# A change to a kernel

A Trainium2 kernel in raw Bass. Each change is traced through the code before it is run; then its result is given, and at the end why.

## The inputs

From the reference program:

~~~python
D_MODEL = 1024
BATCH = 1
SEQ = 512
DEPTH = 1
CHUNK = 64
POOL_WIDTH = D_MODEL // 2
POOL_GROUPS = 4
POOL_GROUP_DIM = POOL_WIDTH // POOL_GROUPS
POOL_WINDOWS = (2, 4, 8, 16)
CONV_WIDTH = D_MODEL // 2
CONV_K = 31
D_FF = 4 * D_MODEL
IN_COLS = POOL_WIDTH + 2 * CONV_WIDTH + 2 * D_MODEL
EPS = 1e-6
DEPTH_2 = 2
N_A_LAYERS = DEPTH_2 // 2
N_B_LAYERS = DEPTH_2 - N_A_LAYERS
A_HEADS = 8
A_DK = 128
A_DV = 128
A_CONV = 4
A_CHUNK = 64
A_QK = A_HEADS * A_DK
A_V = A_HEADS * A_DV
A_IN = 2 * A_QK + 2 * A_V + 2 * A_HEADS
B_HEADS = 16
B_KV_HEADS = 4
B_GROUP = B_HEADS // B_KV_HEADS
B_DH = 64
B_WINDOW = 128
B_BLOCK = 128
FFN_DIM = 2816
FFN_CONV = 3
_drawn_inputs = setup_inputs
def setup_inputs(seed=0):
    out = dict(first_inputs(seed))
    for name, value in second_inputs(seed + 1).items():
        if name != "x":
            out[name + "_2"] = value
    return out
def setup_inputs(seed=0):
    import zlib
    import numpy as np
    out = dict(_drawn_inputs(seed))
    spreads = {}
    factors = {'conv_ln_b': 5.376,
     'a_onorm_2': 3.128,
     'kv_norm_2': 4.917,
     'kv_b_2': 5.575,
     'b_norm_2': 8.0,
     'b_b_q_2': 8.0,
     'b_b_o_2': 14.699,
     'f_conv_b_2': 4.492,
     'b_sinks_2': 8.0}
    for name, (base, spread) in spreads.items():
        noise = np.random.default_rng([zlib.crc32(name.encode()), seed]).standard_normal(out[name].shape)
        drawn = base * np.exp(spread * noise) if base else spread * noise
        out[name] = __import__('jax').numpy.asarray(drawn.astype(out[name].dtype))
    for name, factor in factors.items():
        out[name] = (out[name] * factor).astype(out[name].dtype)
    return out
~~~

## The kernel

This version passes the check below. Parts that the changes do not touch are left out, as marked.

~~~python
from contextlib import ExitStack
import numpy as np
import concourse.bass as bass
from concourse import mybir
from concourse.alu_op_type import AluOpType as ALU
ACT = mybir.ActivationFunctionType
F32 = mybir.dt.float32
F32R = mybir.dt.float32r
P = 128
T = 512
NCH = T // P
HT = T // 2
D = 1024
KT = D // P
EPS = 1e-6
CONV_K = 31
# ... lines 17 to 19 left out
SLOTS = 4
# ... lines 21 to 38 left out
U_END = U_FFN1 + sum(2 * g + 8 for g in MID_GROUPS)
_cols = {}
_n = 0
for _name, _width in (
    ("mix_pre", KT), ("mix_post", KT), ("mlp_pre", KT), ("mlp_post", KT), ("a_norm", KT), ("kv_norm", KT),
# ... lines 44 to 47 left out
):
    _cols[_name] = (_n, _width)
    _n += _width
NPAR = _n
# ... lines 52 to 61 left out
def build(nc, io):
    with ExitStack() as ctx:
# ... lines 64 to 68 left out
        so_far = {"one": 0, "sq": 0, "ss": 0, "hi": 0, "row": 0, "half": 0, "added": 0}
        for tag, squared, split in (("n0", 8, 8), ("ln", 4, 4), ("post0", 8, 0), ("n1", 8, 8), ("post1", 8, 0),
                                    ("na", 8, 8), ("nf0", 8, 8), ("kv", 8, 8), ("bn", 0, 8), ("n_f1", 8, 8),
                                    ("fin", 8, 0)):
            NORMS[tag] = dict(so_far)
            NORMS[tag]["R"] = so_far.get("R", 0)
            so_far["one"] += (squared > 0) + (tag in POST)
            so_far["row"] += (squared > 0 and tag != "n1") + (tag in POST)
            so_far["sq"] += squared + (tag in POST)
            so_far["half"] += tag in POST
            so_far["added"] += tag in POST and tag != "post0"
            so_far["ss"] += max(squared - (2 if tag in POST else 1), 0)
            so_far["hi"] += split
            so_far["R"] = NORMS[tag]["R"] + (tag in ("n0", "na", "nf0", "kv", "n_f1")) \
# ... lines 83 to 90 stand in the diff
            if tag in ("f0", "f1") and kind in FFN_STEPS:
                return "ffn_" + kind, FFN_STEPS[kind] if tag == "f1" else 0
            return name, 0
        def S(name):
            name = shared(name)[0]
            if name not in sems:
                sems[name] = ctx.enter_context(nc.semaphore(name))
            return sems[name]
        X = sb("X", KT * T)
        pairA = (sb("A_hi", KT * T, F32R), sb("A_lo", KT * T, F32R))
        pairB = (sb("B_hi", KT * T, F32R), sb("B_lo", KT * T, F32R))
        Y = sb("Y", KT * T)
        raw = sb("w_raw", SLOTS * 1024)
        w_hi = sb("w_hi", SLOTS * 1024, F32R)
        w_lo = sb("w_lo", SLOTS * 1024, F32R)
        par = sb("par", NPAR)
# ... lines 107 to 119 left out
        ps = [ctx.enter_context(nc.psum_tensor(f"ps{b}", [P, 512], F32)) for b in range(8)]
        def par_col(name, k=0):
            c = _cols[name][0] + k
            return par[:, c:c + 1] if isinstance(c, int) else par[:, bass.ds(c, 1)]
        def tile(buf, m, n=1):
            return buf[:, m * T:(m + n) * T] if isinstance(m, int) else buf[:, bass.ds(m * T, n * T)]
# ... lines 126 to 158 left out
        def count(name, n):
            return n + CREDIT.get(name, 0) + shared(name)[1]
        def credit(eng, *names):
            for name in names:
                eng.sem_inc(S(name), CREDIT[name])
# ... lines 164 to 166 left out
        def split_hi(act, r, s):
            act.wait_ge(S(f"raw_in{s}"), 16 * (r + 1))
            act.wait_ge(S(f"unit_done{s}"), count(f"unit_done{s}", r))
            c = slice(s * 1024, (s + 1) * 1024)
            nc.scalar.activation(w_hi[:, c], raw[:, c], ACT.Copy).then_inc(S(f"w_hi{s}"), 1)
        def split_lo(dve, r, s):
            dve.wait_ge(S(f"w_hi{s}"), count(f"w_hi{s}", r + 1))
            c = slice(s * 1024, (s + 1) * 1024)
            nc.vector.tensor_tensor(w_lo[:, c], raw[:, c], w_hi[:, c].bitcast(F32), ALU.subtract)\
                .then_inc(S(f"w_lo{s}"), 1)
        def split_lo_half(dve, r, s, part):
            if part == 0:
                dve.wait_ge(S(f"w_hi{s}"), count(f"w_hi{s}", r + 1))
            c = slice(s * 1024 + part * 512, s * 1024 + (part + 1) * 512)
            last = nc.vector.tensor_tensor(w_lo[:, c], raw[:, c], w_hi[:, c].bitcast(F32), ALU.subtract)
            if part:
                last.then_inc(S(f"w_lo{s}"), 1)
        def split_lo_pool(pool, r, s):
            pool.wait_ge(S(f"w_hi{s}"), count(f"w_hi{s}", r + 1))
            c = slice(s * 1024, (s + 1) * 1024)
            nc.gpsimd.tensor_tensor(w_lo[:, c], raw[:, c], w_hi[:, c].bitcast(F32), ALU.subtract)\
                .then_inc(S(f"w_lo{s}"), 1)
        def ahead(eng, split, r, k):
            split(eng, r + (k + LEAD) // SLOTS, (k + LEAD) % SLOTS)
        def unit_wait(pe, r, s):
            pe.wait_ge(S(f"w_hi{s}"), count(f"w_hi{s}", r + 1))
            pe.wait_ge(S(f"w_lo{s}"), count(f"w_lo{s}", r + 1))
            pe.wait_ge(S(f"evac{(s + 2) % SLOTS}"), count(f"evac{(s + 2) % SLOTS}", r + 1 if s >= 2 else r))
        def blocks(pe, bank, s, pair, first, n, at=0, wait=None):
            for k in range(n):
                if wait:
                    wait(k)
# ... lines 199 to 204 left out
        def part_blocks(pe, bank, s, pair, first, end, total=KT, wait=None):
            for k in range(first, end):
                if wait:
                    wait(k)
                c = slice(s * 1024 + k * P, s * 1024 + (k + 1) * P)
                hi, lo = tile(pair[0], k), tile(pair[1], k)
                pe.matmul(ps[bank][:], w_hi[:, c], hi, start=k == 0, stop=False)
                pe.matmul(ps[bank][:], w_hi[:, c], lo, start=False, stop=False)
                last = pe.matmul(ps[bank][:], w_lo[:, c], hi, start=False, stop=k == total - 1)
            return last
        def two_units(pe, r, pair, wait, late, n=KT):
            for s in range(2):
                unit_wait(pe, r, s)
                part_blocks(pe, s, s, pair, 0, n - late, n, wait)
            for s in range(2):
                part_blocks(pe, s, s, pair, n - late, n, n, wait).then_inc(S(f"unit_done{s}"), 1)
        def open_bank(s, spare):
            return s if s < 2 else spare + s - 2
        def open_segment(pe, r, s, pair, first, end, wait, spare):
            if first == 0:
                pe.wait_ge(S(f"w_hi{s}"), count(f"w_hi{s}", r + 1))
                pe.wait_ge(S(f"w_lo{s}"), count(f"w_lo{s}", r + 1))
                if s < 2:
                    pe.wait_ge(S(f"evac{s + 2}"), count(f"evac{s + 2}", r))
            last = part_blocks(pe, open_bank(s, spare), s, pair, first, end, KT, wait)
            if end == KT:
                last.then_inc(S(f"unit_done{s}"), 1)
        def open_hi(pe, r, s, pair, k, spare):
            if k == 0:
                pe.wait_ge(S(f"w_hi{s}"), count(f"w_hi{s}", r + 1))
                pe.wait_ge(S(f"w_lo{s}"), count(f"w_lo{s}", r + 1))
                if s < 2:
                    pe.wait_ge(S(f"evac{s + 2}"), count(f"evac{s + 2}", r))
            c = slice(s * 1024 + k * P, s * 1024 + (k + 1) * P)
            out = ps[open_bank(s, spare)][:]
            pe.matmul(out, w_hi[:, c], tile(pair[0], k), start=k == 0, stop=False)
            pe.matmul(out, w_lo[:, c], tile(pair[0], k), start=False, stop=False)
        def open_lo(pe, s, pair, k, spare):
            c = slice(s * 1024 + k * P, s * 1024 + (k + 1) * P)
            last = pe.matmul(ps[open_bank(s, spare)][:], w_hi[:, c], tile(pair[1], k), start=False, stop=k == KT - 1)
            if k == KT - 1:
                last.then_inc(S(f"unit_done{s}"), 1)
        def open_row(pe, tag):
# ... lines 248 to 271 stand in the diff
                pe.wait_ge(S(tag + "_hi"), count(tag + "_hi", k + 1))
                for s in range(3):
                    open_hi(pe, r, s, pair, k, spare)
                pe.wait_ge(S(tag + "_lo"), count(tag + "_lo", k + 1))
                for s in range(3):
                    open_lo(pe, s, pair, k, spare)
            token_sums(pe, tag, KT, 2)
            open_segment(pe, r, 3, pair, 0, KT, wait, spare)
        def open_late(pe, r, pair, tag, spare, late=2):
            wait = pair_wait(tag)(pe)
            for s in range(3):
                open_segment(pe, r, s, pair, 0, KT - late, wait, spare)
            token_sums(pe, tag, KT, 2)
            for s in range(3):
                open_segment(pe, r, s, pair, KT - late, KT, wait, spare)
            open_row(pe, tag)
            open_segment(pe, r, 3, pair, 0, KT, wait, spare)
        def unit_after_opening(pe, r, s, pair):
            pe.wait_ge(S(f"w_hi{s}"), count(f"w_hi{s}", r + 1))
            pe.wait_ge(S(f"w_lo{s}"), count(f"w_lo{s}", r + 1))
            pe.wait_ge(S(f"evac{s}"), count(f"evac{s}", r))
            blocks(pe, s % 2, s, pair, 0, KT).then_inc(S(f"unit_done{s}"), 1)
        def unit(pe, r, s, pair, n=KT, wait=None):
            unit_wait(pe, r, s)
            blocks(pe, s % 2, s, pair, 0, n, wait=wait).then_inc(S(f"unit_done{s}"), 1)
# ... lines 297 to 343 stand in the diff
                nc.scalar.activation(part_of(R, side), part_of(ps[POST_BANKS[post][2][side]], side), ACT.Copy)                    .then_inc(S(post + "_R"), 1)
            for m in range(KT):
                if m == 0:
                    act.wait_ge(S(xtag), count(xtag, 1))
                    nc.scalar.activation(part_of(tile(pair[0], 0), 0), part_of(tile(X, 0), 0), ACT.Copy,
                                         scale=par_col(g, 0))
                    row_copy(0)
                    act.wait_ge(S(xtag), count(xtag, 3))
                    nc.scalar.activation(part_of(tile(pair[0], 0), 1), part_of(tile(X, 0), 1), ACT.Copy,
                                         scale=par_col(g, 0)).then_inc(S(tag + "_hi"), 1)
                    row_copy(1)
                else:
                    act.wait_ge(S(xtag), count(xtag, m + 3))
                    nc.scalar.activation(tile(pair[0], m), tile(X, m), ACT.Copy, scale=par_col(g, m))\
                        .then_inc(S(tag + "_hi"), 1)
                square(act, tag, m, tile(X, m))
        def square(act, tag, m, src, scale=1.0):
            if m > 1:
                act.wait_ge(S(tag + "_ss"), count(tag + "_ss", max(1, m - 2)))
            nc.scalar.activation(tile(SQ, m % 2), src, ACT.Square, scale=scale).then_inc(S(tag + "_sq"), 1)
        def part_of(ap, side):
            return ap[:, side * HT:(side + 1) * HT]
        def square_part(act, tag, side, src, scale=1.0):
            if side == 0:
                act.wait_ge(S(tag + "_ss"), count(tag + "_ss", KT - 3))
            nc.scalar.activation(part_of(tile(SQ, (KT - 1) % 2), side), src, ACT.Square, scale=scale)\
                .then_inc(S(tag + "_sq"), 1)
        def norm_lo(dve, tag, g, pair, m):
            dve.wait_ge(S(tag + "_hi"), count(tag + "_hi", m + 1))
            nc.vector.scalar_tensor_tensor(out=tile(pair[1], m), in0=tile(X, m), scalar=par_col(g, m),
                                           in1=tile(pair[0], m).bitcast(F32), op0=ALU.mult, op1=ALU.subtract)\
                .then_inc(S(tag + "_lo"), 1)
# ... lines 376 to 393 left out
        def token_sums(pe, tag, n, bank):
            pe.wait_ge(S(tag + "_ss"), count(tag + "_ss", n - 1))
            for c in range(NCH):
                last = pe.matmul(ps[bank][:, c:c + 1], SS[:, c * P:(c + 1) * P], ones[:, 0:1],
                                 start=c == 0, stop=c == NCH - 1)
            last.then_inc(S(tag + "_sum"), 1)
# ... lines 400 to 421 left out
        def side_blocks(pe, bank, pair, side, first, end, n):
            s = SLOTS - 1
            for k in range(first, end):
                c = slice(s * 1024 + k * P, s * 1024 + (k + 1) * P)
                hi, lo = part_of(tile(pair[0], k), side), part_of(tile(pair[1], k), side)
                out = part_of(ps[bank[side]], side)
                pe.matmul(out, w_hi[:, c], hi, start=k == 0, stop=False)
                pe.matmul(out, w_hi[:, c], lo, start=False, stop=False)
                last = pe.matmul(out, w_lo[:, c], hi, start=False, stop=k == n - 1)
# ... lines 431 to 433 left out
        def last_unit(pe, pair, tag, n=KT):
# ... lines 435 to 441 left out
            side_blocks(pe, out, pair, 1, n // 2, n, n).then_inc(S(f"unit_done{SLOTS - 1}"), 1)
# ... lines 443 to 453 left out
            spread(pe, tok[:, NCH:2 * NCH], rows[1], range(2, NCH)).then_inc(S(tag + "_row"), 1)
        def norm_row(act, tag, bank=2):
            act.wait_ge(S(tag + "_row"), count(tag + "_row", 1))
            nc.scalar.activation(R[:], ps[bank + 1][:], ACT.Copy).then_inc(S(tag + "_R"), 1)
        def pair_wait(tag):
            def wait(pe):
                def at(k):
                    pe.wait_ge(S(tag + "_hi"), count(tag + "_hi", k + 1))
                    pe.wait_ge(S(tag + "_lo"), count(tag + "_lo", k + 1))
# ... lines 463 to 469 stand in the diff
            nonlocal yo
            yo += n
            assert yo <= KT * T
            return Y[:, yo - n:yo]
        AU = [carve(T + APAD + 1) for _ in range(2)]
        AC = [carve(T) for _ in range(2)]
        AT = [carve(T) for _ in range(2)]
        KQ = carve(2 * T)
# ... lines 478 to 506 left out
        PER = dict(d_c0=3, d_tap=9, d_th=4, d_qkv=3, d_gate=1, d_sq=8, d_tr=2, d_trv=1, d_gb=16,
# ... lines 508 to 557 left out
        def delta_pe(pe, h, more):
            at = head_count(h)
            r = rnd(U_DELTA, h + 1)
            def out_part(s, first, end):
                if first == 0:
                    pe.wait_ge(S(f"w_hi{s}"), count(f"w_hi{s}", rnd(U_AOUT, 0) + 1))
                    pe.wait_ge(S(f"w_lo{s}"), count(f"w_lo{s}", rnd(U_AOUT, 0) + 1))
                    if s < 2:
                        pe.wait_ge(S(f"evac{s + 2}"), count(f"evac{s + 2}", rnd(U_AOUT, 0)))
                if first < KT - 1:
                    part_blocks(pe, open_bank(s, 4), s, pairB, first, min(end, KT - 1), wait=o_wait(pe))
            def part(s, first, n):
# ... lines 570 to 576 left out
                if first + n == KT:
                    last.then_inc(S(f"unit_done{s}"), 1)
# ... lines 579 to 707 left out
        def conv_c0(act, h, k):
            act.wait_ge(S(f"evac{k}"), count(f"evac{k}", rnd(U_DELTA, h) + 1))
            nc.scalar.activation(AC[k % 2], AU[k % 2][:, APAD:APAD + T], ACT.Copy,
                                 scale=half[:, bass.ds(8 + (k * 8 + h) * 4 + 3, 1)]).then_inc(S("d_c0"), 1)
# ... lines 712 to 722 left out
        def token_squares(act, at, name, ready, n, bank, sums, squares):
            act.wait_ge(S(ready), at(ready, n))
# ... lines 725 to 739 left out
        def token_scale(act, name, out, bank, scale):
            for c in range(NCH):
                nc.scalar.activation(chunk(out, c), chunk(ps[bank], c), ACT.Copy, scale=scale(c)).then_inc(S(name), 1)
        def delta_act(act, h, more):
# ... lines 744 to 759 left out
            for l in range(1, 6):
                for i in range(2):
                    n = 2 * (l - 1) + i + 1
                    act.wait_ge(S("d_ttr"), at("d_ttr", n))
                    if l < 5:
                        a.activation(pair64(TTC, i), ps[6 + i][:, 0:P], ACT.Copy).then_inc(S("d_ttc"), 1)
                    else:
                        for b in range(2):
                            half_ = slice(64 * b, 64 * b + 64)
                            a.activation(two(TTF[:, 2 * i * P:2 * (i + 1) * P])[half_, :, half_],
                                         two(ps[6 + i][:, 0:P])[half_], ACT.Copy).then_inc(S("d_ttc"), 1)
# ... lines 771 to 800 left out
            a.activation(tile(pairB[0], h), O2, ACT.Copy).then_inc(S("o_hi"), 1)
# ... lines 802 to 837 left out
        def delta_dve(dve, h, more):
# ... lines 839 to 848 left out
            for c in range(NCH):
# ... lines 850 to 855 left out
                if c % 2:
# ... lines 857 to 864 left out
                    v.tensor_tensor(two(pair64(TTC, i)), twice(ident64), x, ALU.subtract).then_inc(S("d_tt"), 1)
# ... lines 866 to 876 left out
            for l in range(1, 7):
# ... lines 878 to 896 left out
                for i in range(2):
                    dve.wait_ge(S("d_pt"), at("d_pt", 2 * l - 1 + i))
                    if l < 6:
                        t = columns(pair64(TC, i), l, 0)
                        v.tensor_tensor(t, t, columns(ps[6 + i][:, 0:P], l, 0), ALU.subtract).then_inc(S("d_tt"), 1)
# ... lines 902 to 977 left out
        def residual_act(act, base, tag, g, pair, end=False, opened=False, led=0):
            for i in range(2):
                for k in range(SLOTS):
# ... lines 981 to 995 left out
                    if g:
                        nc.scalar.activation(tile(pair[0], m), tile(X, m), ACT.Copy, scale=par_col(g, m))\
                            .then_inc(S(tag + "_hi"), 1)
                    square(act, tag, m, tile(X, m))
        def residual_dve(dve, base, tag, g, pair, bias=None, end=False, opened=False, led=0, banks=(0, 1, 0, 1)):
# ... lines 1001 to 1027 left out
        def hidden_rounds(eng, base, first, n, one_round, opened=1):
# ... lines 1029 to 1034 left out
        def hidden_segment(pe, r, s, pair, first, end, n, wait=None, fresh=False):
# ... lines 1036 to 1057 left out
        def ffn_pe(pe, L, base, inpair, mid, ntag, end=False):
# ... lines 1059 to 1073 left out
        def ffn_act(act, L, base, mid, ntag, next_tag, next_g, next_pair, end=False):
            t = f"f{L}"
            for up, down, first, n in ffn_bases(base):
                def one_round(i, begin):
                    for k in range(SLOTS):
# ... lines 1079 to 1101 left out
                        else:
                            act.wait_ge(S(t + "_prod"), count(t + "_prod", q + 1))
                            nc.scalar.activation(tile(mid[0], 2 * i + k // 2), PR[k // 2], ACT.Copy)\
                                .then_inc(S(t + "_hi"), 1)
# ... lines 1106 to 1112 left out
        def ffn_dve(dve, L, base, mid, ntag, next_tag, next_g, next_pair, end=False):
# ... lines 1114 to 1116 left out
            v.tensor_scalar(half[:, 104:170], par[:, c:c + 66], 0.5, None, ALU.mult).then_inc(S(t + "_half"), 1)
            v.tensor_scalar(half[:, 170:192], par[:, b:b + 22], 0.5, None, ALU.mult).then_inc(S(t + "_half"), 1)
# ... lines 1119 to 1126 left out
            for up, down, first, n in ffn_bases(base):
                def one_round(i, begin):
                    for k in range(SLOTS):
# ... lines 1130 to 1151 left out
                        if side:
                            dve.wait_ge(S(t + "_gate"), count(t + "_gate", q + 1))
                            dve.wait_ge(S(t + "_tap"), count(t + "_tap", 4 * q + 4))
                            if not begin:
                                dve.wait_ge(S(t + "_lo"), count(t + "_lo", q - 1))
# ... lines 1157 to 1169 left out
        def ffn_pool(pool, L, base, mid):
            t = f"f{L}"
            for up, down, first, n in ffn_bases(base):
                with pool.Fori(0, n // 2) as i:
                    for j in range(2):
                        pool.wait_ge(S(t + "_hi"), count(t + "_hi", first + 2 * i + j + 1))
                        nc.gpsimd.tensor_tensor(tile(mid[1], 2 * i + j), PR[j],
                                                    tile(mid[0], 2 * i + j).bitcast(F32), ALU.subtract)\
                                                        .then_inc(S(t + "_lo"), 1)
# ... lines 1179 to 1235 left out
        def attention_pe(pe):
# ... lines 1237 to 1246 left out
            def weights_wait(r, s):
                pe.wait_ge(S(f"w_hi{s}"), count(f"w_hi{s}", r + 1))
                pe.wait_ge(S(f"w_lo{s}"), count(f"w_lo{s}", r + 1))
            def part(m, first, end):
                s = m % SLOTS
                if m < KT:
# ... lines 1253 to 1262 left out
                    if end == KT:
                        last.then_inc(S(f"unit_done{s}"), 1)
                else:
# ... lines 1266 to 1271 left out
                    part_blocks(pe, s, s, pairA, first, end, wait=wait_o)
# ... lines 1273 to 1292 left out
            for s in range(3):
                part_blocks(pe, s, s, pairA, KT - 2, KT, wait=wait_o).then_inc(S(f"unit_done{s}"), 1)
            part(KT + 3, 0, KT - 2)
            part_blocks(pe, 3, 3, pairA, KT - 2, KT, wait=wait_o).then_inc(S("unit_done3"), 1)
            for s in range(SLOTS):
                weights_wait(rnd(U_BO, 1), s)
                pe.wait_ge(S(f"evac{s}"), count(f"evac{s}", rnd(U_BO, 1)))
                blocks(pe, s, s, pairA, 0, KT).then_inc(S(f"unit_done{s}"), 1)
        def attention_act(act):
# ... lines 1302 to 1310 left out
            for m in range(2):
                act.wait_ge(S("v_tr"), count("v_tr", m + 1))
                a.activation(VA_T[m], ps[4 + m][:], ACT.Copy).then_inc(S("v_t"), 1)
# ... lines 1314 to 1335 left out
            for t in range(KT):
# ... lines 1337 to 1343 left out
                a.activation(tile(pairA[0], t), ps[VBANK][:], ACT.Copy).then_inc(S("t_hi"), 1)
            residual_act(act, U_BO, "n_f1", "f_norm1", pairB, led=2)
        def attention_dve(dve):
# ... lines 1347 to 1369 left out
            def q_tile(t):
# ... lines 1371 to 1375 left out
                v.tensor_scalar(QT[t % 2], AW, par_col("b_q", t), 0.125, ALU.add, ALU.mult).then_inc(S("q_t"), 1)
# ... lines 1377 to 1385 left out
            def maxima(t, e):
# ... lines 1387 to 1389 left out
                v.tensor_reduce(mx, sc3(t, e), mybir.AxisListType.X, ALU.max).then_inc(S("s_mx"), 1)
# ... lines 1391 to 1440 left out
        def second_block_pe(pe):
# ... lines 1442 to 1458 left out
            open_segment(pe, rnd(U_DELTA, 0), 2, pairA, 0, 3, wait_na, 4)
# ... lines 1460 to 1463 left out
            open_segment(pe, rnd(U_DELTA, 0), 2, pairA, 3, 6, wait_na, 4)
            open_row(pe, "na")
            open_segment(pe, rnd(U_DELTA, 0), 2, pairA, 6, KT, wait_na, 4)
            open_segment(pe, rnd(U_DELTA, 0), 3, pairA, 0, KT, wait_na, 4)
# ... lines 1468 to 1482 left out
            part_blocks(pe, 0, 0, pairA, 4, KT).then_inc(S("unit_done0"), 1)
# ... lines 1484 to 1488 left out
            for s in range(SLOTS):
                part_blocks(pe, open_bank(s, 4), s, pairB, KT - 1, KT, wait=o_wait(pe)).then_inc(S(f"unit_done{s}"), 1)
# ... lines 1491 to 1496 left out
        def second_block_act(act):
            a = nc.scalar
            act.wait_ge(S("row_in"), 32)
            a.activation(TW[0], tailw, ACT.Copy).then_inc(S("pw_hi"), 1)
# ... lines 1501 to 1508 left out
            a.activation(Z2, Z1, ACT.Exp, scale=-1.0).then_inc(S("g_act"), 1)
            a.activation(BETA, BETA, ACT.Tanh, scale=0.5).then_inc(S("g_act"), 1)
# ... lines 1511 to 1518 left out
            a.activation(DT, ps[2][:], ACT.Copy).then_inc(S("d_gb"), 16)
            a.activation(EGC, ps[6][:, 64:64 + HC], ACT.Exp).then_inc(S("g_done"), 1)
            a.activation(EGL, ps[6][:, 128:128 + HC], ACT.Exp).then_inc(S("g_done"), 1)
            a.activation(NGC, ps[6][:, 64:64 + HC], ACT.Copy, scale=-1.0).then_inc(S("g_done"), 1)
            a.activation(GROW[0:HC, :], ps[7][0:HC, 0:P], ACT.Copy).then_inc(S("g_act"), 1)
            act.wait_ge(S("g_act"), count("g_act", 5))
            act.dma_start(gc_rows.rearrange("h (c t) -> (h c) t", c=NCH), GROW[0:HC, :]).then_inc(S("gc_out"), 16)
# ... lines 1526 to 1534 left out
            act.wait_ge(S("gc_out"), count("gc_out", 16))
# ... lines 1536 to 1542 left out
        def second_block_dve(dve):
# ... lines 1544 to 1610 left out
            last_tile = tile(X, KT - 1)
# ... lines 1612 to 1622 left out
            for side in range(2):
                dve.wait_ge(S("fin_row"), count("fin_row", side + 1))
                for m in range(KT):
                    if side == 0 and m == 2:
                        token_mean_part(dve, "fin", D, 1)
                    x = part_of(tile(X, m), side)
                    v.scalar_tensor_tensor(out=x, in0=x, scalar=par_col("final", m), in1=part_of(ps[POST_BANKS["fin"][2][side]], side),
                                           op0=ALU.mult, op1=ALU.mult).then_inc(S("final"), 1)
        def second_block_pool(pool):
# ... lines 1632 to 1640 left out
            token_rsqrt(pool, "kv")
            for m in range(2, 4 + KT):
                if m > 3:
                    pool.wait_ge(S("s_n"), count("s_n", 8 * (m - 4) + 8))
                split_lo_pool(pool, rnd(U_Q, m // SLOTS), m % SLOTS)
            sum_squares(pool, "n_f1", KT)
            token_rsqrt(pool, "n_f1")
            ffn_pool(pool, 1, U_FFN1, pairA)
            sum_squares(pool, "fin", KT)
# ... lines 1650 to 1659 stand in the diff
            sp.dma_start(pwraw, io["pw"]).then_inc(S("pw_in"), 16)
            with sp.Fori(1, U_END // SLOTS) as r:
                for s in range(SLOTS):
                    sp.wait_ge(S(f"w_lo{s}"), count(f"w_lo{s}", r))
                    sp.dma_start(raw[:, s * 1024:(s + 1) * 1024],
                                 io["ws"][bass.ds(r * SLOTS + s, 1)].rearrange("a p n -> p (a n)"))\
                        .then_inc(S(f"raw_in{s}"), 16)
            for side in range(2):
                for m in range(0, KT, 2):
                    sp.wait_ge(S("final"), count("final", side * KT + m + 2))
# ... lines 1670 to 1676 stand in the diff
            pe.wait_ge(S("const"), count("const", 2))
            keep_warm(pe, 19)
            def glu_round(i, first):
                if first:
                    open_loaded(pe, rnd(U_GLU, i), pairA, "n0", 6)
                    return
                for s in range(SLOTS):
                    (unit_after_opening if s < 2 else unit)(pe, rnd(U_GLU, i), s, pairA)
            glu_round(0, True)
# ... lines 1686 to 1691 left out
            def mix(g):
# ... lines 1693 to 1695 left out
                c = slice(g * P, (g + 1) * P)
# ... lines 1697 to 1715 left out
            def branch(s, half_, first, wait=None):
                return blocks(pe, s % 2 + 2 * half_, s, pairB, first, 4, 4 * half_, wait=wait)
            pe.wait_ge(S("mixed_lo"), count("mixed_lo", 4))
            for s in range(SLOTS):
# ... lines 1720 to 1726 left out
                branch(s, 1, 4).then_inc(S(f"unit_done{s}"), 1)
            for s in range(SLOTS):
                unit_wait(pe, rnd(U_BRANCH, 1), s)
                branch(s, 0, 0, pair_wait("ln")(pe))
                branch(s, 1, 0).then_inc(S(f"unit_done{s}"), 1)
# ... lines 1732 to 1755 left out
            mlp_group(3, False, True)
            unit_wait(pe, rnd(U_MLP, 15), SLOTS - 1)
            last_unit(pe, pairB, "post1")
            norm_pe(pe, "post1")
            keep_warm(pe, 8)
            second_block_pe(pe)
        @block.scalar
        def _(act):
            act.wait_ge(S("const"), count("const", 2))
# ... lines 1765 to 1770 stand in the diff
                        ahead(act, split_hi, rnd(U_GLU, i), k)
                    norm_row(act, "n0")
                for k in range(SLOTS):
                    if not first:
                        ahead(act, split_hi, rnd(U_GLU, i), k)
                    if k % 2:
                        act.wait_ge(S(f"evac{k}"), count(f"evac{k}", rnd(U_GLU, i) + 1))
                        nc.scalar.activation(TH, TG[:, 0:T], ACT.Tanh, scale=0.5).then_inc(S("glu_th"), 1)
            def conv_first(j):
# ... lines 1780 to 1782 left out
                nc.scalar.activation(ps[4 + j][:], VP[:, j * VPW + CONV_K - 1:j * VPW + CONV_K - 1 + T], ACT.Identity,
                                     scale=par_col("conv_w", j * CONV_K + CONV_K - 1), bias=par_col("conv_b", j))\
# ... lines 1785 to 1787 left out
            nc.scalar.activation(pw[0][:], pwraw, ACT.Copy).then_inc(S("pw_hi"), 1)
# ... lines 1789 to 1791 left out
            for k in range(SLOTS):
                ahead(act, split_hi, rnd(U_POOL, 0), k)
                if k < 2:
                    conv_first(2 + k)
            def gate_tanh(i, k):
                act.wait_ge(S(f"evac{k}"), count(f"evac{k}", rnd(U_GATE, i) + 1))
                nc.scalar.activation(SG[:, (4 * i + k) * T:(4 * i + k + 1) * T], TG[:, (k % 2) * T:(k % 2 + 1) * T],
                                     ACT.Tanh, scale=0.5).then_inc(S("gate_th"), 1)
            def pooled_hi(g):
                act.wait_ge(S("pooled"), count("pooled", g + 1))
                nc.scalar.activation(tile(pairB[0], g), PO[g], ACT.Copy).then_inc(S("pooled_hi"), 1)
            def mixed_hi(g):
                act.wait_ge(S("mix_done"), count("mix_done", g + 1))
                nc.scalar.activation(tile(pairB[0], 4 + g), ps[2 + g % 2][:], ACT.Copy,
                                     scale=par_col("pool_scale", g)).then_inc(S("mixed_hi"), 1)
            for i in range(4):
                for k in range(SLOTS):
                    ahead(act, split_hi, rnd(U_GATE, i), k)
# ... lines 1810 to 1823 left out
            def ln_hi(j):
                act.wait_ge(S("ln_z"), count("ln_z", j + 1))
                nc.scalar.activation(tile(pairB[0], j), tile(CV, j), ACT.Copy).then_inc(S("ln_hi"), 1)
            for j in range(4):
# ... lines 1828 to 1830 left out
                nc.scalar.activation(TG[:, (j % 2) * T:(j % 2 + 1) * T], tile(CV, j), ACT.Identity,
                                     scale=half[:, j:j + 1], bias=half[:, 4 + j:5 + j]).then_inc(S("ln_y"), 1)
# ... lines 1833 to 1847 left out
            act.dma_start(X[:], io["xT"]).then_inc(S("x_back"), 16)
            act.wait_ge(S("br_lo"), count("br_lo", 8))
            for i in range(2):
                for k in range(SLOTS):
# ... lines 1852 to 1854 left out
                    if m == KT - 1:
                        act.wait_ge(S("post0_half"), count("post0_half", 1))
                        for side in range(2):
# ... lines 1858 to 1860 left out
                            last = nc.scalar.activation(part_of(tile(Y, m), side), part_of(ps[POST_BANKS["post0"][0][side]], side), ACT.Copy,
                                                        scale=0.5)
# ... lines 1863 to 1865 left out
                    nc.scalar.activation(tile(Y, m), ps[k % 2][:], ACT.Copy, scale=0.5).then_inc(S(f"evac{k}"), 1)
# ... lines 1867 to 1875 left out
            def mlp_group(g, first, last):
                for i in range(2):
                    for k in range(SLOTS):
                        r = rnd(U_MLP, g * 4 + i)
                        opened = first and i == 0
                        if not opened:
                            ahead(act, split_hi, r, k)
# ... lines 1883 to 1885 left out
                        bank = open_bank(k, 6) if opened else k % 2
# ... lines 1887 to 1889 left out
                        nc.scalar.activation(tile(pairB[0], 4 * i + k), MS[:, (k % 2) * T:(k % 2 + 1) * T], ACT.Copy)\
                            .then_inc(S("mlp_hi"), 1)
                for i in range(2):
                    for k in range(SLOTS):
                        ahead(act, split_hi, rnd(U_MLP, g * 4 + 2 + i), k)
# ... lines 1895 to 1899 left out
                        elif last:
# ... lines 1901 to 1905 left out
            mlp_group(3, False, True)
            second_block_act(act)
        @block.vector
        def _(dve):
            v = nc.vector
            credit(dve, *(f"evac{s}" for s in range(SLOTS)))
            credit(dve, "mlp_sq", "t_lo", "d_o1", "d_o2")
            v.memset(ones[:], 1.0).then_inc(S("const"), 1)
            v.memset(mhalf[:, 0:NCH], -0.5)
# ... lines 1915 to 1926 stand in the diff
            def glu_round(i, first):
                for k in range(SLOTS):
                    r = rnd(U_GLU, i)
                    if not first:
                        ahead(dve, split_lo, r, k)
                    bank = open_bank(k, 6) if first else k % 2
                    n = 2 * i + k // 2
                    if k % 2 == 0:
                        if first and k == 0:
# ... lines 1936 to 1947 left out
            def conv_tap(n):
# ... lines 1949 to 1954 left out
                end = t == CONV_K - 2
                v.scalar_tensor_tensor(out=tile(CV, j) if end else ps[4 + j][:], in0=x,
                                       scalar=par_col("conv_w", j * CONV_K + t), in1=ps[4 + j][:],
                                       op0=ALU.mult, op1=ALU.add).then_inc(S("conv_out" if end else "conv_step"), 1)
# ... lines 1959 to 1962 left out
            assert sum(STEP_TAPS.values()) == 4 * (CONV_K - 1)
# ... lines 1964 to 1968 left out
            v.tensor_tensor(pw[1][:], pwraw, pw[0][:].bitcast(F32), ALU.subtract).then_inc(S("pw_lo"), 1)
# ... lines 1970 to 2063 left out
            def add_normed(tag, xtag, g, next_tag, next_g, mean):
# ... lines 2065 to 2069 left out
                def added(m, of, n, tmp):
                    dve.wait_ge(S(tag + "_t"), count(tag + "_t", n))
                    v.tensor_tensor(of(tile(X, m)), of(tile(X, m)), tmp, ALU.add).then_inc(S(xtag), 1)
# ... lines 2073 to 2092 left out
            dve.wait_ge(S("x_back"), count("x_back", 16))
# ... lines 2094 to 2133 left out
            def post1_mean(side):
# ... lines 2135 to 2139 left out
                if side:
                    dve.wait_ge(S("pw_hi"), count("pw_hi", 2))
                    v.tensor_tensor(TW[1], tailw, TW[0].bitcast(F32), ALU.subtract).then_inc(S("pw_lo"), 1)
# ... lines 2143 to 2152 left out
        def _(pool):
# ... lines 2154 to 2158 left out
            pool.wait_ge(S("cst_in"), count("cst_in", 16))
            step = 0
            for g, window in enumerate(POOL_WINDOWS):
# ... lines 2162 to 2184 left out
                g_.tensor_tensor(PO[g], dst[:, 16:UPW], u[:, 16:UPW], ALU.subtract).then_inc(S("pooled"), 1)
# ... lines 2186 to 2190 left out
            for u in POOL_SPLIT_UNITS:
                r, s = u // SLOTS, u % SLOTS
                pool.wait_ge(S(f"w_hi{s}"), count(f"w_hi{s}", r + 1))
                c = slice(s * 1024, (s + 1) * 1024)
                g_.tensor_tensor(w_lo[:, c], raw[:, c], w_hi[:, c].bitcast(F32), ALU.subtract)\
                    .then_inc(S(f"w_lo{s}"), 1)
            sum_squares(pool, "ln", 4)
            token_rsqrt(pool, "ln")
            def lo_part(tag, m, src, dst, ready=None):
                pool.wait_ge(S(tag + "_hi"), count(tag + "_hi", ready if ready is not None else m + 1))
                g_.tensor_tensor(tile(dst[1], m), src, tile(dst[0], m).bitcast(F32), ALU.subtract)\
                    .then_inc(S(tag + "_lo"), 1)
# ... lines 2203 to 2217 left out
def _pack(inp):
    f = np.float32
    ws = np.zeros((U_END, P, 1024), f)
# ... lines 2221 to 2245 left out
        for part in range(4):
# ... lines 2247 to 2251 left out
        first = 0
# ... lines 2253 to 2273 left out
    par = np.zeros((P, NPAR), f)
# ... lines 2275 to 2315 left out
def kernel(**inputs):
# ... lines 2317 to 2320 left out
    io = {k: nc.dram_tensor("d_" + k, v.shape, F32, kind="ExternalInput").ap() for k, v in packed.items()}
    io["out"] = nc.dram_tensor("d_out", (P, KT * T), F32, kind="ExternalOutput").ap()
# ... lines 2323 to 2326 left out
~~~

## The check

Each version is built for the chip and then run in the instruction-level simulator with its race detector on. The run must end, and the outputs must be finite and agree with the reference within bounds. A version can fail by a data race, a semaphore race, a deadlock, NaN or inf, wrong values, a read of memory that it has not written, or a refusal by the build. The simulator fills memory that was never written with NaN and refuses most reads of bytes that still belong to an earlier tile.

## Change 1, to the kernel above

~~~diff
--- before.py
+++ after.py
@@ -83,8 +83,13 @@
                 + 2 * (tag in ("post0", "post1"))
         KINDS = {"hi": "hi", "lo": "hi", "sq": "sq", "ss": "ss", "sum": "one", "ms": "one", "rt": "one", "row": "row",
                  "R": "R", "half": "half", "added": "added"}
+        FIRST_WEIGHTS = dict(w_first0="x_back", w_first1="gc_out", w_first2="out")
         FFN_STEPS = dict(half=2, pad=2, c0=44, tap=88, th=22, gate=22, prod=22, hi=22, lo=22)
         def shared(name):
+            if name in FIRST_WEIGHTS:
+                return FIRST_WEIGHTS[name], 0
+            if name in FIRST_WEIGHTS.values():
+                return name, 16
             tag, _, kind = name.rpartition("_")
             if tag in NORMS and kind in KINDS:
                 return "norm_" + kind, NORMS[tag][KINDS[kind]]
@@ -248,24 +253,28 @@
             pe.wait_ge(S(tag + "_rt"), count(tag + "_rt", 1))
             spread(pe, tok[:, NCH:2 * NCH], 3).then_inc(S(tag + "_row"), 1)
         def open_loaded(pe, r, pair, tag, spare):
+            for k in range(FIRST_TILES):
+                wait_first(pe, "first_hi", k)
+                pe.wait_ge(S(tag + "_hi"), count(tag + "_hi", k + 1))
+                for s in range(SLOTS):
+                    first_product(pe, s, w_hi, pair[0], k, spare)
+                wait_first(pe, "first_lo", k)
+                for s in range(SLOTS):
+                    first_product(pe, s, w_lo, pair[0], k, spare)
+                pe.wait_ge(S(tag + "_lo"), count(tag + "_lo", k + 1))
+                for s in range(SLOTS):
+                    first_product(pe, s, w_hi, pair[1], k, spare)
             wait = pair_wait(tag)(pe)
-            for q in range(4):
-                for s in range(q):
-                    if q == 2 and s < 2:
-                        pe.wait_ge(S(f"w_hi{s}"), count(f"w_hi{s}", r + 1))
-                        pe.wait_ge(S(f"w_lo{s}"), count(f"w_lo{s}", r + 1))
-                    open_segment(pe, r, s, pair, 2 * q, 2 * q + 2, wait, spare)
-                if q < 2:
-                    pe.wait_ge(S("early_hi"), count("early_hi", q + 1))
-                    pe.wait_ge(S("early_lo"), count("early_lo", q + 1))
-                    part_blocks(pe, open_bank(q, spare), q, pair, 0, 2 * q + 2, KT, wait)
-                elif q == 2:
-                    open_segment(pe, r, q, pair, 0, 2 * q + 2, wait, spare)
-            token_sums(pe, tag, KT, 2)
-            open_segment(pe, r, 3, pair, 0, KT - 4, wait, spare)
-            pe.wait_ge(S("cst_in"), count("cst_in", 16))
-            open_row(pe, tag)
-            open_segment(pe, r, 3, pair, KT - 4, KT, wait, spare)
+            for s in range(SLOTS):
+                pe.wait_ge(S(f"w_hi{s}"), count(f"w_hi{s}", r + 1))
+                pe.wait_ge(S(f"w_lo{s}"), count(f"w_lo{s}", r + 1))
+                if s == SLOTS - 1:
+                    token_sums(pe, tag, KT, 2)
+                    pe.wait_ge(S("cst_in"), 32)
+                    part_blocks(pe, open_bank(s, spare), s, pair, FIRST_TILES, KT - 1, KT, wait)
+                    open_row(pe, tag)
+                part_blocks(pe, open_bank(s, spare), s, pair, KT - 1 if s == SLOTS - 1 else FIRST_TILES, KT, KT, wait)\
+                    .then_inc(S(f"unit_done{s}"), 1)
         def open_by_tile(pe, r, pair, tag, spare):
             wait = pair_wait(tag)(pe)
             for k in range(KT):
@@ -297,47 +306,83 @@
         def evac_wait(eng, r, s):
             eng.wait_ge(S(f"unit_done{s}"), count(f"unit_done{s}", r + 1))
         FIRST_SQ = [tile(SG, 1 + m) for m in range(KT)]
-        def early_half(s, part):
-            return slice(s * 1024 + part * 512, s * 1024 + (part + 1) * 512)
+        FIRST_TILES = 4
+        FIRST_PIECES = ((0, 1), (1, 2), (2, 4))
+        def wait_first(eng, name, k):
+            eng.wait_ge(S(name), count(name, [first <= k < end for first, end in FIRST_PIECES].index(True) + 1))
+        def blocks_of_all(ap, first, end):
+            return ap.rearrange("p (s n) -> p s n", s=SLOTS)[:, :, first * P:end * P]
+        def later_half(ap, s):
+            return ap[:, s * 1024 + FIRST_TILES * P:(s + 1) * 1024]
+        def first_product(pe, s, weights, part, k, spare):
+            pe.matmul(ps[open_bank(s, spare)][:], weights[:, s * 1024 + k * P:s * 1024 + (k + 1) * P], tile(part, k),
+                      start=k == 0 and weights is w_hi and part is pairA[0], stop=False)
         def first_norm_act(act):
+            def high(m):
+                x_loaded(act, m)
+                nc.scalar.activation(tile(pairA[0], m), tile(X, m), ACT.Copy, scale=par_col("mix_pre", m))\
+                    .then_inc(S("n0_hi"), 1)
             def squares(*tiles):
                 for m in tiles:
                     nc.scalar.activation(FIRST_SQ[m], tile(X, m), ACT.Square).then_inc(S("n0_sq"), 1)
-            for q in range(SLOTS):
-                x_loaded(act, 2 * q)
-                for m in (2 * q, 2 * q + 1):
-                    nc.scalar.activation(tile(pairA[0], m), tile(X, m), ACT.Copy, scale=par_col("mix_pre", m))\
-                        .then_inc(S("n0_hi"), 1)
-                if q < 2:
-                    act.wait_ge(S(f"raw_in{q}"), 16)
-                    for part, done in enumerate(("early_hi", f"w_hi{q}")):
-                        c = early_half(q, part)
-                        nc.scalar.activation(w_hi[:, c], raw[:, c], ACT.Copy).then_inc(S(done), 1)
-                else:
-                    split_hi(act, 0, q)
-                if q:
-                    squares(2 * q - 2, 2 * q - 1)
-            squares(KT - 2, KT - 1)
+            def weights_high(s):
+                act.wait_ge(S(f"raw_in{s}"), 16)
+                nc.scalar.activation(later_half(w_hi, s), later_half(raw, s), ACT.Copy).then_inc(S(f"w_hi{s}"), 1)
+            for i, (first, end) in enumerate(FIRST_PIECES):
+                for m in range(first, end):
+                    high(m)
+                act.wait_ge(S(f"w_first{i}"), 16)
+                nc.scalar.activation(blocks_of_all(w_hi, first, end), blocks_of_all(raw, first, end), ACT.Copy)\
+                    .then_inc(S("first_hi"), 1)
+            squares(0, 1)
+            high(4)
+            high(5)
+            squares(2)
+            high(6)
+            high(7)
+            weights_high(0)
+            squares(3, 4)
+            weights_high(1)
+            squares(5, 6)
+            weights_high(2)
+            squares(7)
+            weights_high(3)
         def first_low_parts(dve):
-            for q in range(SLOTS):
-                for m in (2 * q, 2 * q + 1):
-                    x_loaded(dve, m)
-                    norm_lo(dve, "n0", "mix_pre", pairA, m)
-                if q < 2:
-                    for part, (ready, done) in enumerate((("early_hi", "early_lo"), (f"w_hi{q}", f"w_lo{q}"))):
-                        dve.wait_ge(S(ready), count(ready, 1 if part else q + 1))
-                        c = early_half(q, part)
-                        nc.vector.tensor_tensor(w_lo[:, c], raw[:, c], w_hi[:, c].bitcast(F32), ALU.subtract)\
-                            .then_inc(S(done), 1)
-                else:
-                    split_lo(dve, 0, q)
-        def first_sum_squares(dve):
-            for m in range(1, KT):
+            def low(m):
+                x_loaded(dve, m)
+                norm_lo(dve, "n0", "mix_pre", pairA, m)
+            def added(m):
                 dve.wait_ge(S("n0_sq"), count("n0_sq", m + 1))
                 if m > 1:
                     dve.wait_ge(S("n0_ss"), count("n0_ss", m - 1))
                 nc.vector.tensor_tensor(SS[:], FIRST_SQ[0] if m == 1 else SS[:], FIRST_SQ[m], ALU.add)\
                     .then_inc(S("n0_ss"), 1)
+            def weights_low(s):
+                dve.wait_ge(S(f"w_hi{s}"), count(f"w_hi{s}", 1))
+                nc.vector.tensor_tensor(later_half(w_lo, s), later_half(raw, s), later_half(w_hi, s).bitcast(F32),
+                                        ALU.subtract).then_inc(S(f"w_lo{s}"), 1)
+            for i, (first, end) in enumerate(FIRST_PIECES):
+                for m in range(first, end):
+                    low(m)
+                dve.wait_ge(S("first_hi"), count("first_hi", i + 1))
+                nc.vector.tensor_tensor(blocks_of_all(w_lo, first, end), blocks_of_all(raw, first, end),
+                                        blocks_of_all(w_hi, first, end).bitcast(F32), ALU.subtract)\
+                    .then_inc(S("first_lo"), 1)
+            low(4)
+            low(5)
+            added(1)
+            low(6)
+            low(7)
+            weights_low(0)
+            added(2)
+            added(3)
+            weights_low(1)
+            added(4)
+            added(5)
+            weights_low(2)
+            added(6)
+            added(7)
+            weights_low(3)
         def norm_act(act, tag, g, pair, post, xtag):
             def row_copy(side):
                 act.wait_ge(S(xtag), count(xtag, 2 * side + 2))
@@ -463,7 +508,7 @@
                 return at
             return wait
         def x_loaded(eng, m):
-            eng.wait_ge(S(f"x_in{m // 2}"), 16)
+            eng.wait_ge(S(f"x_in{m if m < 2 else 2 if m < FIRST_TILES else 3}"), 16)
         o = 0
         yo = 0
         def carve_y(n):
@@ -1650,10 +1695,18 @@
             token_rsqrt_parts(pool, "fin")
         @block.sync
         def _(sp):
-            sp.dma_start(par[:], io["par"]).then_inc(S("par_in"), 16)
-            for q in range(SLOTS):
-                sp.dma_start(tile(X, 2 * q, 2), io["xT"][:, 2 * q * T:2 * (q + 1) * T]).then_inc(S(f"x_in{q}"), 16)
-                sp.dma_start(raw[:, q * 1024:(q + 1) * 1024], io["ws"][q]).then_inc(S(f"raw_in{q}"), 16)
+            c = _cols["mix_pre"][0]
+            sp.dma_start(par[:, c:c + KT], io["par"][:, c:c + KT]).then_inc(S("par_in"), 16)
+            for i, (first, end) in enumerate(FIRST_PIECES):
+                sp.dma_start(tile(X, first, end - first), io["xT"][:, first * T:end * T]).then_inc(S(f"x_in{i}"), 16)
+                sp.dma_start(blocks_of_all(raw[:], first, end), io["ws"][0:SLOTS, :, first * P:end * P]
+                             .rearrange("a p n -> p a n")).then_inc(S(f"w_first{i}"), 16)
+            sp.dma_start(tile(X, FIRST_TILES, KT - FIRST_TILES), io["xT"][:, FIRST_TILES * T:KT * T])\
+                .then_inc(S("x_in3"), 16)
+            for s in range(SLOTS):
+                sp.dma_start(later_half(raw, s), io["ws"][s][:, FIRST_TILES * P:KT * P]).then_inc(S(f"raw_in{s}"), 16)
+            c += KT
+            sp.dma_start(par[:, c:NPAR], io["par"][:, c:NPAR]).then_inc(S("cst_in"), 16)
             sp.dma_start(cst[:], io["cst"]).then_inc(S("cst_in"), 16)
             sp.dma_start(rowp, io["row"].broadcast_to([P, 48])).then_inc(S("row_in"), 16)
             sp.dma_start(tailw, io["tail"]).then_inc(S("row_in"), 16)
@@ -1670,7 +1723,7 @@
                     sp.dma_start(io["out"][:, m * T:(m + 2) * T].rearrange("p (m t) -> p m t", m=2)[:, :, side * HT:(side + 1) * HT],
                                  tile(X, m, 2).rearrange("p (m t) -> p m t", m=2)[:, :, side * HT:(side + 1) * HT])\
                         .then_inc(S("out"), 16)
-            sp.wait_ge(S("out"), 16 * KT)
+            sp.wait_ge(S("out"), count("out", 16 * KT))
         @block.tensor
         def _(pe):
             credit(pe, *(f"unit_done{s}" for s in range(SLOTS)))
@@ -1765,6 +1818,7 @@
             nc.scalar.activation(SS[:, 0:1], ones[:, 0:1], ACT.Copy)
             act.wait_ge(S("par_in"), count("par_in", 16))
             first_norm_act(act)
+            act.wait_ge(S("cst_in"), 32)
             def glu_round(i, first):
                 if first:
                     for k in range(2, SLOTS):
@@ -1915,12 +1969,12 @@
             v.memset(mhalf[:, NCH:2 * NCH], 0.5).then_inc(S("const"), 1)
             v.memset(VP, 0.0).then_inc(S("zeros"), 1)
             dve.wait_ge(S("par_in"), count("par_in", 16))
+            first_low_parts(dve)
+            dve.wait_ge(S("cst_in"), 32)
             def par_range(name, n):
                 return par[:, _cols[name][0]:_cols[name][0] + n]
             for at, name, n in ((0, "ln_g", 4), (4, "ln_b", 4), (8, "a_conv", 96)):
                 v.tensor_scalar(half[:, at:at + n], par_range(name, n), 0.5, None, ALU.mult).then_inc(S("halved"), 1)
-            first_low_parts(dve)
-            first_sum_squares(dve)
             token_mean(dve, "n0", 2, D)
             for k in range(2, SLOTS):
                 ahead(dve, split_lo, rnd(U_GLU, 0), k)
~~~

### Trace

1. Hunks in order.
 - `shared`: `w_first0/1/2` alias the semaphores `x_back`, `gc_out`, `out`. Those three names gain an offset of 16 in `count`.
 - `open_loaded`: a tile-major opening over banks 0, 1, 6, 7 for tiles 0..3, then each unit's tiles 4..7. `cst_in` is awaited at 32.
 - First-norm helpers: `first_hi`/`first_lo` replace `early_hi`/`early_lo`. ACT and DVE work on pieces (0,1), (1,2), (2,4) of all slots, then on later halves of `raw`, `w_hi`, `w_lo`. Squares and sums are interleaved.
 - `x_loaded`: index map 0, 1, 2, 3.
 - Sync: `par` is loaded in two DMAs, and X and `raw` in pieces. `cst_in` gets two DMAs.
 - Final `out` wait goes through `count`.
 - ACT: `cst_in` 32 after `first_norm_act`.
 - DVE: `first_low_parts` moves before the halving of `par`, with `cst_in` 32 between.

2. Aliased semaphores. `w_first0` resolves to `x_back`; the sync DMA brings it to 16 and ACT waits on literal 16. The second use is `act.dma_start(X[:], io["xT"]).then_inc(S("x_back"), 16)`, which ends at 32; `dve.wait_ge(S("x_back"), count("x_back", 16))` now asks for 32. Could the second DMA fill the first wait? ACT itself issues it, far after its own wait of 16 has passed, so no.

3. `gc_out` has the same shape: 16 from `w_first1`, 16 from the ACT DMA, and `count("gc_out", 16)` = 32. ACT is issuer and waiter, so this closes on ACT's program order.

4. `out`: 16 from `w_first2`, then 2 sides × 4 stores × 16 = 128, total 144. The wait asks for 16*8 + 16 = 144. The stores wait on `final`, which DVE raises at the end of the network, long after ACT's wait of 16 on `w_first2`. No mixed fill exists.

5. X loading. Piece 0 is tile 0 on `x_in0`, piece 1 is tile 1 on `x_in1`, piece 2 is tiles 2 and 3 on `x_in2`, and tiles 4..7 are on `x_in3`. `m if m < 2 else 2 if m < FIRST_TILES else 3` gives 0,1,2,2,3,3,3,3. One DMA per semaphore, so each wait of 16 means landed.

6. Weight bytes. `blocks_of_all(raw[:], first, end)` is [128, 4, n*128], stepping 1024 inside the partition; the source `ws[0:4, :, ...]` becomes p, a, n with the same shape. Blocks 0..3 are covered by the pieces. `later_half` covers columns 512..1023 of each slot, loaded as `[:, 512:1024]` on `raw_in{s}`. Dim 0 is still the partition, and the engine operands are 3-D patterns in SBUF, which is legal by the Trainium skill's SBUF page. The sync queue's `raw_in{s}` reaches 16, then 32 in Fori trip 1; `split_hi` for round 1 waits 16*2 = 32. These agree.

7. Does Fori trip 1 overwrite `raw` slot s too early? It waits `w_lo{s}` ≥ 1, raised by `weights_low(s)`. DVE's reads of blocks 0..3 stand earlier on DVE, which the Trainium skill describes as strict FIFO with each op draining before the next. ACT's reads are ordered by `first_hi` and `w_hi{s}`, both awaited by DVE. Closed.

8. PE opening, k=0: `wait_first` gives index 0, so `first_hi` ≥ 1, then `n0_hi` ≥ 1. Four matmuls of `w_hi` with `pair[0]` use start=True on banks 0, 1, 6, 7. Then `first_lo` ≥ 1 and `w_lo`×hi with start=False; then `n0_lo` ≥ 1 and `w_hi`×lo with start=False. The start test needs both `weights is w_hi` and `part is pairA[0]`, so the third product does not clear again. k=1 waits 2; k=2 and 3 wait 3. Each open group owns a bank, so no has_written bit is cleared by another group.

9. Tail: for s=0, `w_hi0` and `w_lo0` at 1, `part_blocks` 4..8 with stop at k=7, then `unit_done0`. Same for 1 and 2. For s=3: token sums to bank 2, tiles 4..6, `open_row` (bank 3), tile 7, `unit_done3`. Every tile is multiplied three times, once per product kind. No evac wait is dropped that mattered: the old opening had none for slots 0 and 1 (`part_blocks` directly), and `open_segment` asks only when s < 2 at first == 0.

10. Is there a cycle? ACT in `first_norm_act` waits only on DMAs. DVE waits on ACT and its own `n0_ss`. After piece 3, DVE's `low(4)` needs `n0_hi` 5, which ACT gives after squares 0, 1. `added(3)` needs four squares; ACT reaches `squares(3, 4)` after `weights_high(0)`. `weights_low(1)` needs `weights_high(1)`, next on ACT. `added(5)` needs `squares(5, 6)`, and `added(7)` needs `squares(7)`, before `weights_high(3)`. PE needs `w_lo3`, then `n0_ss` 7, both already given. `open_row` needs the rt value, derived from `token_mean`, which needs the sum PE has already issued. No cycle.

11. Sums: `added(1)` reads FIRST_SQ 0 and 1 after `n0_sq` 2; ACT's touch of `SS[:, 0:1]` precedes those squares. m from 2 waits `n0_ss` m-1. Seven increments, as `NORMS` counts (8-1).

12. `par`. The first DMA writes mix_pre, columns 0..7 since it is the first name; the second writes 8..NPAR. Until `cst_in` 32, ACT and DVE read only `par_col("mix_pre", m)`. `par_range("ln_g", 4)` and others follow DVE's wait. Two DMAs share `cst_in`, and 32 is the full total, so it is sound for ACT, DVE and PE.

13. Pool keeps `pool.wait_ge(S("cst_in"), count("cst_in", 16))`. Two DMAs now feed that semaphore, and the Trainium skill's DMA page warns that two in flight can fill a partial count. Can this wait be met by a mixture? It can if Pool reaches it early. Lines 2154 to 2158, before it, are left out. The printed uses of `token_rsqrt` (`ln`, `kv`, `n_f1`) are all on Pool, and `open_row` of n0 needs `n0_rt`. If Pool computes it too, it must come before this wait, as the pooling loop starts right after. That value needs DVE's `token_mean(dve, "n0", 2, D)`, which now follows `dve.wait_ge(S("cst_in"), 32)`. In that case both DMAs are finished before Pool arrives, and 16 is merely redundant. Without it this would be a semaphore race. The printed lines favour the ordered reading without proving it.

14. For the data behind that wait: the pooled inputs come out of units evacuated after DVE's wait of 32, so constants used with them are ordered through that chain.

15. Slot reuse: the round 1 split into `w_hi` slot 0 waits `unit_done0`, raised after all slot 0 products. DVE's reads of `w_hi0` precede `first_lo` and `w_lo0`, both awaited by PE. Closed. The later `halved` increments stay ahead of DVE's `token_mean`, and DVE waits on nothing that needs them.

16. Weighing: counts, banks, bytes and aliases agree. The riskiest place is Pool's wait at 16 on a semaphore now fed twice; `dve.wait_ge(S("cst_in"), 32)` before `token_mean` closes it if n0's rsqrt sits on Pool ahead of it, as the structure suggests. The forecast is a pass, with a semaphore race as the remaining risk.

Verdict before the run: it passes the check (chance of passing: 75 in 100).

### Result

The version passed the check.

## Why change 1 passed

A near version failed with a semaphore race:

~~~text
SemaphoreRace: Activation (I-9947) waits for semaphore $101 x_in >= 16, which can be met by SP (I-53) (incremented it to 16) and also by SP (I-59) (incremented it to 64): on hardware the wait may pass after either.
~~~

From that version to this one (the hunks that bear on the fault; 4 others are left out):

~~~diff
--- before.py
+++ after.py
@@ -84,6 +84,11 @@
         KINDS = {"hi": "hi", "lo": "hi", "sq": "sq", "ss": "ss", "sum": "one", "ms": "one", "rt": "one", "row": "row",
                  "R": "R", "half": "half", "added": "added"}
+        FIRST_WEIGHTS = dict(w_first0="x_back", w_first1="gc_out", w_first2="out")
         FFN_STEPS = dict(half=2, pad=2, c0=44, tap=88, th=22, gate=22, prod=22, hi=22, lo=22)
         def shared(name):
+            if name in FIRST_WEIGHTS:
+                return FIRST_WEIGHTS[name], 0
+            if name in FIRST_WEIGHTS.values():
+                return name, 16
             tag, _, kind = name.rpartition("_")
             if tag in NORMS and kind in KINDS:
@@ -327,5 +332,5 @@
                 for m in range(first, end):
                     high(m)
-                act.wait_ge(S("w_first"), 16 * (i + 1))
+                act.wait_ge(S(f"w_first{i}"), 16)
                 nc.scalar.activation(blocks_of_all(w_hi, first, end), blocks_of_all(raw, first, end), ACT.Copy)\
                     .then_inc(S("first_hi"), 1)
@@ -504,5 +509,5 @@
             return wait
         def x_loaded(eng, m):
-            eng.wait_ge(S("x_in"), 16 * (m + 1 if m < 2 else m // 2 + 2))
+            eng.wait_ge(S(f"x_in{m if m < 2 else 2 if m < FIRST_TILES else 3}"), 16)
         o = 0
         yo = 0
@@ -1693,14 +1698,14 @@
             c = _cols["mix_pre"][0]
             sp.dma_start(par[:, c:c + KT], io["par"][:, c:c + KT]).then_inc(S("par_in"), 16)
-            for first, end in FIRST_PIECES:
-                sp.dma_start(tile(X, first, end - first), io["xT"][:, first * T:end * T]).then_inc(S("x_in"), 16)
+            for i, (first, end) in enumerate(FIRST_PIECES):
+                sp.dma_start(tile(X, first, end - first), io["xT"][:, first * T:end * T]).then_inc(S(f"x_in{i}"), 16)
                 sp.dma_start(blocks_of_all(raw[:], first, end), io["ws"][0:SLOTS, :, first * P:end * P]
-                             .rearrange("a p n -> p a n")).then_inc(S("w_first"), 16)
-            for m in range(FIRST_TILES, KT, 2):
-                sp.dma_start(tile(X, m, 2), io["xT"][:, m * T:(m + 2) * T]).then_inc(S("x_in"), 16)
+                             .rearrange("a p n -> p a n")).then_inc(S(f"w_first{i}"), 16)
+            sp.dma_start(tile(X, FIRST_TILES, KT - FIRST_TILES), io["xT"][:, FIRST_TILES * T:KT * T])\
+                .then_inc(S("x_in3"), 16)
             for s in range(SLOTS):
                 sp.dma_start(later_half(raw, s), io["ws"][s][:, FIRST_TILES * P:KT * P]).then_inc(S(f"raw_in{s}"), 16)
             c += KT
-            sp.dma_start(par[:, c:NPAR], io["par"][:, c:NPAR]).then_inc(S("par_in"), 16)
+            sp.dma_start(par[:, c:NPAR], io["par"][:, c:NPAR]).then_inc(S("cst_in"), 16)
             sp.dma_start(cst[:], io["cst"]).then_inc(S("cst_in"), 16)
             sp.dma_start(rowp, io["row"].broadcast_to([P, 48])).then_inc(S("row_in"), 16)
~~~

The likeliest break is in the opening loads, where ACT and DVE start on X pieces while several SP DMAs are in flight. The near version put all X pieces on one `x_in` and waited with `16 * (m + 1 if m < 2 else m // 2 + 2)`. Its five X DMAs took the total to 16, 32, 48, 64 and 80. The message says the Activation wait for `x_in >= 16` could be met by I-53 (total 16) or by I-59 (total 64, by count the DMA for tiles 4 and 5).

The rule is in the message and in the Trainium skill's DMA page: a DMA's 16 arrives as parts from engines that finish independently, so another DMA in flight can fill a partial count. Here each piece has its own semaphore, through `.then_inc(S(f"x_in{i}"), 16)` and `"x_in3"`, and `x_loaded` waits for the full 16 of the matching one.

`w_first` had the same shape in the near version and is likewise split. Its three parts borrow `x_back`, `gc_out` and `out`, whose later waits are raised by 16 through `count`. Their second increments come from DMAs issued well after ACT has passed its first wait. A race on the shared `w_first` was not reported, so that part is likely, not run.

On a chip. No chip run of this version is shown, and a pass in the simulator leaves that open.

The trace in hindsight. Step 5 decided it: "One DMA per semaphore, so each wait of 16 means landed". Steps 2 to 4 closed the reuse of the borrowed names, with recounted totals 32, 32 and 144.

Step 7 is false in "each op draining before the next": the skill's Vector page says a next op that is not held starts earlier. The conclusion stands on the in-order queue and the increment on the last `w_lo` write.

Step 13 rested on left-out lines before Pool's `cst_in` wait of 16, and step 14 on an unprinted chain. The pass shows that the checker found no race there. It does not show which unseen line orders it.

To carry over. When a load is cut into pieces that are consumed while later pieces are in flight, check that every increment that a partial wait does not count is ordered after that wait or after the increments that it counts, unless the waiter already knows, through earlier waits, that enough increments have landed to meet it. If an old semaphore is borrowed, check that its later increments are ordered after the first wait or after the increments that it counts, and that its later thresholds are raised.
